# A change to a kernel

A Trainium2 kernel in raw Bass. Each change is traced through the code before it is run; then its result is given, and at the end why.

## The inputs

From the reference program:

~~~python
D_MODEL = 1024
BATCH = 1
SEQ = 256
DEPTH = 2
DEC_BATCH = 8
DEC_SEQ = 4
PAST_LEN = 1024
PAGE_SIZE = 128
HG_HEADS = 4
HG_DIM = 128
HG_WIDTH = HG_HEADS * HG_DIM
SSM_HEADS = 8
SSM_HEAD_DIM = 64
SSM_WIDTH = SSM_HEADS * SSM_HEAD_DIM
SSM_GROUPS = 2
SSM_STATE = 128
SSM_CONV = 4
SSM_CONV_DIM = SSM_WIDTH + 2 * SSM_GROUPS * SSM_STATE
ATT_WINDOWS = (128, 512, 2048)
ATT_DILATIONS = (1, 4, 16)
ATT_N_GROUPS = 3
ATT_HEADS = 4
ATT_HEAD_DIM = 64
ATT_WIDTH = ATT_HEADS * ATT_HEAD_DIM
ATT_KEYS = 128
ATT_BLOCK = 128
ATT_SCALE = ATT_HEAD_DIM ** -0.5
SCAN_CHUNK = 64
OFF_HG = 0
OFF_SSM = OFF_HG + 4 * HG_WIDTH
OFF_ATT = OFF_SSM + SSM_WIDTH + SSM_CONV_DIM + SSM_HEADS
OFF_GATE = OFF_ATT + ATT_N_GROUPS * 3 * ATT_WIDTH
N_IN = OFF_GATE + 3 * D_MODEL
D_FF = 11 * D_MODEL // 4
N_EXPERTS = 8
TOP_K = 2
D_FF_EXPERT = 7 * D_MODEL // 2
N_DENSE = (DEPTH + 1) // 2
N_MOE = DEPTH // 2
EPS = 1e-6
kernel_name = 'hybrid_hgrn2_ssd_dilated_decoder_step'
~~~

The reference program's inputs, by name, type and shape:

~~~text
x_prompt: float32 [1, 256, 1024]
x_sample: float32 [8, 4, 1024]
state_hgrn: float32 [2, 8, 4, 128, 128]
state_ssm: float32 [2, 8, 8, 64, 128]
state_conv: float32 [2, 8, 3, 1024]
cache_kv_w128: float32 [2, 8, 128, 2, 4, 64]
cache_kv_w512: float32 [2, 8, 512, 2, 4, 64]
cache_kv_w2048: float32 [2, 8, 1024, 2, 4, 64]
w_in: float32 [2, 1024, 8968]
mix_norm: float32 [2, 1024]
hgrn_lb_logits: float32 [2, 512]
hgrn_norm: float32 [2, 128]
ssm_conv_w: float32 [2, 4, 1024]
ssm_conv_b: float32 [2, 1024]
ssm_dt_bias: float32 [2, 8]
ssm_a_log: float32 [2, 8]
ssm_d: float32 [2, 8]
ssm_norm: float32 [2, 512]
att_q_norm: float32 [2, 3, 64]
att_k_norm: float32 [2, 3, 64]
w_out_hgrn: float32 [2, 512, 1024]
w_out_ssm: float32 [2, 512, 1024]
w_out_att: float32 [2, 256, 1024]
w_o: float32 [2, 1024, 1024]
ffn_norm: float32 [2, 1024]
w_ffn_up: float32 [1, 1024, 5632]
w_ffn_down: float32 [1, 2816, 1024]
w_router: float32 [1, 1024, 8]
w_moe_up: float32 [1, 8, 1024, 7168]
w_moe_down: float32 [1, 8, 3584, 1024]
~~~

## The kernel

This version passes the check below. Parts that the changes do not touch are left out, as marked.

~~~python
from contextlib import ExitStack
import concourse.bass as bass
from concourse import mybir
F32 = mybir.dt.float32
I32 = mybir.dt.int32
U32 = mybir.dt.uint32
ALU = mybir.AluOpType
ACT = mybir.ActivationFunctionType
AX = mybir.AxisListType
P = 128
D = 1024
KT = D // P
TP, DB, DS = 256, 8, 4
TS = DB * DS
T = TP + TS
DEPTH = 2
# ... lines 17 to 19 left out
TAIL = CONV - 1
NEXP = 8
# ... lines 22 to 32 left out
BLK = [(0, 128), (128, 128), (256, 32)]
LEVELS = [1, 2, 4, 8, 16, 32, 64, 128]
PADW = TAIL + TP
PADT = PADW + DB * (TAIL + DS)
CW = PADT - TAIL
SLAB = 2048
RING = 4
# ... lines 40 to 45 stand in the diff
NS_HG, NS_SSM, NS_AG, NS_OUT, NS_WO = 8, 6, 21, 5, 4
N_PROJ = 2 * (NS_HG + NS_SSM + NS_AG)
# ... lines 48 to 71 left out
def hybrid_decoder(nc, x_prompt, x_sample, state_hgrn, state_ssm, state_conv, cache_kv_w128, cache_kv_w512,
# ... lines 73 to 78 left out
    with ctx:
        def sb(name, shape, dt=F32):
            return ctx.enter_context(nc.sbuf_tensor(name, shape, dt))
        def sem(name):
            return ctx.enter_context(nc.semaphore(name))
        mem = sb("mem", [P, 18816 + 16384 + RING * SLAB])
        arena = mem[:, 0:18816]
        over = mem[:, 18816:18816 + 16384]
        ring = mem[:, 18816 + 16384:18816 + 16384 + RING * SLAB]
        slot = [ring[:, i * SLAB:(i + 1) * SLAB] for i in range(RING)]
        xT = sb("xT", [P, KT, T])
# ... lines 90 to 92 left out
        eslot = [mem[:, MOE0 + i * ESLAB:MOE0 + (i + 1) * ESLAB] for i in range(MRING)]
        def view(base, at, *shape):
            n = 1
            for s in shape:
                n *= s
            v = base[:, at:at + n]
            if len(shape) == 2:
                v = v.rearrange("p (a b) -> p a b", a=shape[0])
            elif len(shape) == 3:
                v = v.rearrange("p (a b c) -> p a b c", a=shape[0], b=shape[1])
            return v
# ... lines 104 to 156 left out
        whole = [view(arena, 4608, 9, 256), view(arena, 6912, 9, 256), view(hflat, 0, 9, 256),
                 view(arena, 11520, 9, 256), view(arena, 13824, 9, 256), view(arena, 16128, 9, 256)]
# ... lines 159 to 165 left out
        pT2 = view(arena, 9216 + 5 * P, 4, P)
        pTn = view(arena, 9216 + 9 * P, AG, P)
# ... lines 168 to 183 stand in the diff
        top = view(arena, 10008, 3, NEXP)
# ... lines 185 to 196 stand in the diff
        rounds = arena[0:1, 10832:10833].bitcast(I32)
        rstd = arena[:, 10836:10836 + T]
        assert 10836 + T <= MOE0
# ... lines 200 to 217 left out
        reset = sb("reset", [P, T])
# ... lines 219 to 225 stand in the diff
        hv = sb("hv", [SH, DEPTH, 3])
        wdt = sb("wdt", [P, KT, SH])
        dskip = sb("dskip", [P, DEPTH, 4])
# ... lines 229 to 232 left out
        bank = [ctx.enter_context(nc.psum_tensor(f"bank{i}", [P, 512], F32)) for i in range(8)]
        signals = {name: sem(name) for name in PER | FFN_PER}
        raised = dict.fromkeys(PER | FFN_PER, 0)
        def at(name, L, k=1):
            return signals[name], L * PER[name] + k
        def at_norm(name, L, which, k=1):
# ... lines 239 to 247 left out
        bank_filled = [sem(f"bank_filled{i}") for i in range(8)]
        bank_drained = [sem(f"bank_drained{i}") for i in range(8)]
        slab_in = [sem(f"slab_in{i}") for i in range(RING)]
        st_out = sem("st_out")
        ident_ready, consts_ready, vecs_in, x_in = map(sem, ("ident_ready", "consts_ready", "vecs_in", "x_in"))
        lb_ready, wdt_in, cstate_in, stored = map(sem, ("lb_ready", "wdt_in", "cstate_in", "stored"))
# ... lines 254 to 262 left out
        jobs, fills = {}, [0] * 8
        def job(key, b):
            assert key not in jobs, key
            jobs[key] = (b, fills[b])
            fills[b] += 1
# ... lines 268 to 400 left out
        for L in range(DEPTH):
            job(("vecs", L), 4)
        for L in range(DEPTH):
            job(("dskip", L), 4)
        for L in range(DEPTH):
            plan_mixer(L)
            if L == 0:
# ... lines 408 to 415 stand in the diff
        def drained(key):
            b, n = jobs[key]
            return bank_drained[b], n + 1
        def psum(key):
            return bank[jobs[key][0]]
# ... lines 421 to 462 left out
        for L in range(DEPTH):
            plan_slabs(L)
        first_slab = [0, NS_MIX + NS_DENSE]
        def slab(n, nr, w):
# ... lines 467 to 485 stand in the diff
            loop_raised[name] += 1
            return loop_signals[name], 1
        def expert(r, e):
            return r * NEXP + e
        def advance(eng, *names):
            for name in names:
                eng.sem_inc(loop_signals[name], LOOP[name])
        eslabs = []
        for part in ("A", "B"):
            steps = [(0, 2), (2, 2), (4, 2), (6, 2)] if part == "A" else [(0, 3), (3, 3), (6, 2)]
# ... lines 496 to 500 left out
        slab_here = [sem(f"slab_here{i}") for i in range(MRING)]
# ... lines 502 to 513 left out
        def _(sp):
# ... lines 515 to 524 left out
            def store(dst, src):
                sp.dma_start(dst, src).then_inc(stored, 16)
                stores[0] += 1
# ... lines 528 to 543 left out
            for L in range(DEPTH):
# ... lines 545 to 621 left out
                for g, dst in enumerate((p_kv128, p_kv512, p_kv2048)):
                    for b in range(2):
                        if g == 0 and b == 0:
                            continue
                        r = dst[L, 0].rearrange("w two h d -> w (two h d)")
                        store(r[(b * P if g else 0):(b * P if g else 0) + P, :], kvtok[:, b, g, :])
# ... lines 628 to 641 stand in the diff
                        if n >= MRING:
# ... lines 643 to 648 stand in the diff
                            w = 4 * (FA if kind[1] == "A" else FB)
# ... lines 650 to 660 stand in the diff
                sp.wait_ge(s0_in[i], 16 * 4 * DEPTH)
                sp.wait_ge(h0_in[i], 16 * 4 * DEPTH)
        @block.gpsimd
        def _(pool):
            count = [0]
            def step(ins):
                count[0] += 1
                ins.then_inc(pool_order, 1)
                pool.wait_ge(pool_order, count[0])
# ... lines 670 to 672 left out
            gp = nc.gpsimd
# ... lines 674 to 724 left out
            for L in range(DEPTH):
# ... lines 726 to 771 left out
                for m in range(KT):
                    for br in range(2):
# ... lines 774 to 779 stand in the diff
            opened = [0] * 8
            n_slab = [0]
            def open_bank(key):
                b, n = jobs[key]
                assert opened[b] == n, key
                opened[b] += 1
                if n > 0:
                    pe.wait_ge(bank_drained[b], n)
                return bank[b]
            def close_bank(ins, key):
                ins.then_inc(bank_filled[jobs[key][0]], 1)
            def put(out, lhsT, rhs, start=True, stop=True):
                return mm(out, lhsT, rhs, start=start, stop=stop, skip_group_check=True)
            def turn(out, in_):
                k, m = in_.shape
                if m == P:
                    return nc.tensor.transpose(out, in_, ident[0:k, 0:k])
                return put(out, in_, ident[0:k, 0:k])
# ... lines 798 to 836 left out
            def token_rows(key, src, blk, tiles, fourfold=True):
                t0, n = BLK[blk]
# ... lines 839 to 1279 left out
            def mixer(L):
# ... lines 1281 to 1333 left out
                        sample_heads(L, pair - 1)
# ... lines 1335 to 1340 stand in the diff
                    w = take_slab(KT, 256)
# ... lines 1342 to 1355 left out
            def router_tile(m):
                if m == 0:
                    pe.wait_ge(w_router_in, 16)
# ... lines 1359 to 1361 left out
                pe.wait_ge(router_x, m + 1)
# ... lines 1363 to 1367 left out
                pe.wait_ge(router_sq, m + 1)
# ... lines 1369 to 1373 left out
                for b, (t0, n) in enumerate(BLK):
                    key = ("htok", b, m // 4)
                    rows = open_bank(key) if m % 4 == 0 else psum(key)
# ... lines 1377 to 1379 left out
            def dense(L):
# ... lines 1381 to 1397 left out
                for m in range(KT):
                    acc = open_bank(("down", L, m))
                    for half in range(2):
                        w = take_slab(h, P)
                        for k in range(h):
                            if m == 0:
                                pe.wait_ge(*drained(("up", L, half * h + k, 1)))
# ... lines 1405 to 1417 left out
            pe.wait_ge(vecs_in, 16 * 14 * DEPTH)
            for L in range(DEPTH):
                acc = open_bank(("vecs", L))
                ins = turn(acc[:, 0:V_N], arena[0:V_N, 3 * D + P * L:3 * D + P * L + P])
                close_bank(ins, ("vecs", L))
            for L in range(DEPTH):
# ... lines 1424 to 1431 stand in the diff
                for c in range(b + 1):
                    rows = P if c < b else n
                    to = ones[0:P, 0:n] if c < b else causal[0:n, 0:n]
                    put(acc[0:n, 8 * b:8 * b + 8], to, chosen[0:rows, c, :], b == 0, False)
# ... lines 1436 to 1481 stand in the diff
                        kind, k0, nk = eslabs[n]
                        f = FA if kind[1] == "A" else FB
                        pe.wait_ge(*eslab_in(it, n))
                        w = eslab_view(n)
                        for i in range(nk):
                            k = k0 + i
                            strips = w[:, i, :].rearrange("p (j q c) -> p q j c", q=4, c=32)
# ... lines 1489 to 1495 stand in the diff
                        pe.wait_ge(*eslab_in(it, n))
                        w = eslab_view(n)
                        for i in range(4):
                            t = 4 * c + i
                            for b in range(TT):
                                for o in range(4):
                                    ins = put(bank[y_bank[b // 2]][32 * o:32 * o + 32, 256 * (b % 2):256 * (b % 2) + 256],
# ... lines 1503 to 1522 stand in the diff
                    for n in range(8, 11):
                        slab_product(n, gate_bank)
# ... lines 1525 to 1563 stand in the diff
            def step(ins):
                count[0] += 1
                ins.then_inc(act_order, 1)
                act.wait_ge(act_order, count[0])
# ... lines 1568 to 1573 left out
            def empty(ins, key):
                ins.then_inc(bank_drained[jobs[key][0]], 1)
                act.wait_ge(*drained(key))
            def fn(out, in_, f, **kw):
                return nc.scalar.activation(out, in_, f, **kw)
            def copy_out(out, key, src):
                act.wait_ge(*filled(key))
                empty(fn(out, src, ACT.Copy), key)
# ... lines 1582 to 1844 left out
            for L in range(DEPTH):
                vr = arena[:, 3 * D + P * L:3 * D + P * L + P]
                rows = [(V_MIX, mix_norm[L].rearrange("(a p) -> a p", p=P)),
# ... lines 1848 to 1866 left out
            for L in range(DEPTH):
# ... lines 1868 to 1871 left out
                empty(fn(vecs[:, L, V_SN:V_N], psum(key)[:, V_SN:V_N], ACT.Copy), key)
            for L in range(DEPTH):
# ... lines 1874 to 1884 stand in the diff
                ins.then_inc(router_sq, 1)
                act.wait_ge(router_sq, m + 1)
                if m == 5:
                    token_copies(0)
            step(fn(t_ln[:, 0:1], eps[:, :], ACT.Ln))
            key = ("sums", 0)
# ... lines 1891 to 1897 stand in the diff
            token_copies(1)
            act.wait_ge(top_apart, 1)
# ... lines 1900 to 1915 stand in the diff
                        ex, f, n = (exA, FA, done_after["gA"]) if part == "A" else (exB, FB, done_after["gB"])
                        act.wait_ge(*lat("m_slab", it, n))
# ... lines 1918 to 1938 stand in the diff
            ve = nc.vector
            def step(ins):
                count[0] += 1
                ins.then_inc(dve_order, 1)
                dve.wait_ge(dve_order, count[0])
# ... lines 1944 to 1946 left out
            def empty(ins, key):
                ins.then_inc(bank_drained[jobs[key][0]], 1)
                dve.wait_ge(*drained(key))
            def tt(out, a, b, op):
                return ve.tensor_tensor(out, a, b, op)
# ... lines 1952 to 1978 left out
            def hgrn_inputs(L):
# ... lines 1980 to 1998 left out
                dst = xpad[:, :, PADW:PADT].rearrange("p m (b c) -> p m b c", b=DB)[:, :, :, 0:TAIL]
# ... lines 2000 to 2279 left out
            def mixer(L):
# ... lines 2281 to 2343 left out
                    sample_heads(L, pair)
# ... lines 2345 to 2352 stand in the diff
                    say(tt(gates[:, m, :], gates[:, m, :], gates[:, 16 + m, :], ALU.add), "mixed_ready", L, m + 1)
                for m in range(KT):
# ... lines 2355 to 2363 left out
                    if L == DEPTH - 1:
                        g = V_FFN + m
                        ins = ve.tensor_scalar(hT[:, m, :], xT[:, m, :], vecs[:, L, g:g + 1], None, ALU.mult)
                        ins.then_inc(router_x, 1)
                        dve.wait_ge(router_x, m + 1)
# ... lines 2369 to 2484 left out
            step(tt(pick, iota[:, 0:NEXP].unsqueeze(1).unsqueeze(1).to_broadcast([P, 3, 2, NEXP]),
                    topf[:, :, 0:2].unsqueeze(3).to_broadcast([P, 3, 2, NEXP]), ALU.is_equal))
# ... lines 2487 to 2557 stand in the diff
                        ex, f, k0 = (exA, FA, 0) if part == "A" else (exB, FB, TT)
                        for b in range(TT):
                            x = ex[:, b, :]
                            dve.wait_ge(*lat("m_exp", it, k0 + b + 1))
                            sigmoid_times(x, x, bank[b][:, 0:f]).then_inc(*lup("m_gated"))
                    def hidden(part):
                        ex, f, k0 = (exA, FA, 0) if part == "A" else (exB, FB, TT)
                        dve.wait_ge(*lat("m_gated", it, k0 + TT))
                        dve.wait_ge(*lat("m_slab", it, done_after["u" + part]))
                        for b in range(TT):
                            halved(ex[:, b, :], ex[:, b, :], bank[3 + b][:, 0:f], ALU.mult).then_inc(*lup("m_hid"))
                        t0 = 0 if part == "A" else 4 * FA // P
                        for b in range(TT):
# ... lines 2571 to 2597 stand in the diff
        'cache_kv_w2048', 'w_in', 'mix_norm', 'hgrn_lb_logits', 'hgrn_norm', 'ssm_conv_w', 'ssm_conv_b',
# ... lines 2599 to 2604 left out
def kernel(**inputs):
# ... lines 2606 to 2611 left out
    for name in _INS:
        a = _np.ascontiguousarray(inputs[name])
        arrays[f"in_{name}_dram"] = a
        args.append(nc.dram_tensor(f"in_{name}_dram", a.shape, _mybir.dt.from_np(a.dtype), kind="ExternalInput").ap())
    for i, shape in enumerate(_OUTS):
        args.append(nc.dram_tensor(f"out_{i}_dram", shape, _mybir.dt.float32, kind="ExternalOutput").ap())
# ... lines 2618 to 2620 left out
~~~

## The check

Each version is built for the chip and then run in the instruction-level simulator with its race detector on. The run must end, and the outputs must be finite and agree with the reference within bounds. A version can fail by a data race, a semaphore race, a deadlock, NaN or inf, wrong values, a read of memory that it has not written, or a refusal by the build. The simulator fills memory that was never written with NaN and refuses most reads of bytes that still belong to an earlier tile.

## Change 1, to the kernel above

~~~diff
--- before.py
+++ after.py
@@ -40,6 +40,7 @@
 ESLAB = 4608
 MRING = 7
 CAP = 96
+OFF_END = 8192.0
 TT = CAP // 32
 FA, FB = 512, 384
 V_MIX, V_FFN, V_CW, V_CB, V_SN, V_HN, V_LB, V_QN, V_KN, V_N = 0, 8, 16, 48, 56, 60, 61, 65, 68, 71
@@ -168,16 +169,17 @@
         om = [view(over, 2304 + 512 * i, 2, 256) for i in range(2)]
         assert 14592 + AG * 4 * P == 16128 and NKEY + AG * P <= 1400
         qsq = yall[:, 4:8, :]
-        yrows = view(arena, 0, 3, D)
-        htok = view(arena, 6912, 3, D)
         xsq = view(arena, 4608, KT, T)
         hidT = view(arena, 0, TT, FE // P, 32)
-        PM_GAP = 10280 - 3456
-        Pm = [view(arena, 3456 + PM_GAP * i, 3, CAP) for i in range(2)]
-        Pm_pair = arena[:, 3456:3456 + 2 * PM_GAP].rearrange("p (e x) -> p e x", e=2)
-        Pc = view(arena, 3744, 3, TT, P)
-        Cm = view(arena, 4896, TT, T)
-        exB = view(arena, 5760, TT, FB)
+        hraw = view(arena, 3456, KT * CAP)
+        htok = view(arena, 6912, 3, D)
+        htokv = view(arena, 6912, 3, 4, KT * 32)
+        xrow = [xT[:, :, :].rearrange("p k t -> p (k t)")[:, D * b:D * b + D] for b in range(2)]
+        xrow.append(view(arena, 5888, D))
+        ylo = [eslot[0][:, 0:D], eslot[0][:, D:2 * D], eslot[1][:, 0:D]]
+        yhi = [eslot[0][:, 2 * D:3 * D], eslot[0][:, 3 * D:4 * D], eslot[1][:, D:2 * D]]
+        exB = view(arena, 4224, TT, FB)
+        assert 4224 + TT * FB <= 5888
         exA = view(hflat, 0, TT, FA)
         yb = view(hflat, TT * FA, TT, 256)
         lg = view(arena, 9984, 3, NEXP)
@@ -185,12 +187,16 @@
         topi = view(arena, 10032, 3, NEXP).bitcast(U32)
         topf = view(arena, 10056, 3, NEXP)
         chosen = view(arena, 10096, 3, NEXP)
-        comb = view(arena, 10120, 3, NEXP)
-        rank = view(arena, 10148, 3, NEXP)
-        rw = view(arena, 10176, 4, 3)
-        t_ln, t_rstd, t_root = (arena[:, 10192 + 4 * i:10195 + 4 * i] for i in range(3))
-        pick = view(arena, 10208, 3, 2, NEXP)
-        spread = view(arena, 10568, 3, NEXP)
+        rw = view(arena, 10120, 4, 3)
+        t_ln, t_rstd = (arena[:, 10132 + 4 * i:10135 + 4 * i] for i in range(2))
+        pick = view(arena, 10140, 3, 2, NEXP)
+        prod = view(arena, 10188, 3, 2, NEXP)
+        two = lambda i: view(arena, 10236 + 6 * i, 3, 2)
+        order2, first_slot, rank2, near, place, weight2, masked = (two(i) for i in range(7))
+        slot_row = two(7).bitcast(I32)
+        hi_7, hi_at = arena[:, 10284:10287], arena[:, 10287:10290]
+        slot_early, slot_late = arena[:, 10290:10293].bitcast(I32), arena[:, 10293:10296].bitcast(I32)
+        lo_a, lo_b = arena[:, 10296:10299], arena[:, 10299:10302]
         route = arena[:, 9984:10592]
         rcount = arena[0:1, 10764:10768]
         wr = view(arena, 10768, KT, NEXP)
@@ -219,7 +225,7 @@
         iota = sb("iota", [P, P])
         steps = sb("steps", [P, 5 * T])
         dts = steps[0:SH, :].rearrange("p (i t) -> p i t", i=5)
-        hg = [view(arena, 2688, KT, CAP), view(steps, 0, KT, CAP)]
+        hg = [view(arena, 2688, TT, KT, 32), view(steps, 0, TT, KT, 32)]
         kb_half = [v[0:64, 5:9, :] for v in whole] + [view(steps[0:64, :], 0, 4, 256), view(over[0:64, :], 1280, 4, 256)]
         vecs = sb("vecs", [P, DEPTH, V_N])
         lb = sb("lb", [P, DEPTH, 2, 4])
@@ -408,8 +414,8 @@
                 plan_dense(L)
         job(("rank", 0), 4)
         for b in range(3):
-            job(("y", b, 0), (0, 2, 0)[b])
-            job(("y", b, 1), (1, 7, 1)[b])
+            for k in range(2):
+                job(("xrow", b, k), ((5, 6), (7, 3), (0, 1))[b][k])
         def filled(key):
             b, n = jobs[key]
             return bank_filled[b], n + 1
@@ -467,19 +473,27 @@
             return slot[n % RING][:, 0:nr * w].rearrange("p (k n) -> p k n", k=nr)
         def tail4(v):
             return v.rearrange("p (b i) -> p b i", i=DS)
-        def load_rounds(eng):
+        xslots = nc.dram_tensor("xslots", (NEXP * CAP, D), F32).ap()
+        yslots = nc.dram_tensor("yslots", (NEXP * CAP, D), F32).ap()
+        def slots_of(v, e):
+            return [v[CAP * e:CAP * e + CAP, 256 * q:256 * q + 256].rearrange("(p b) c -> p b c", b=TT) for q in range(4)]
+        def load_rounds(eng, end):
             eng.wait_ge(rounds_ready, 1)
-            return eng.value_load(rounds, min_val=1, max_val=-(-T // CAP))
+            eng.reg_load(end, rounds)
         block = ctx.enter_context(nc.Block())
-        LOOP = dict(m_pick=1, m_sel=1, m_gathered=2, m_hg=4, m_turned=1, m_weights=TT, m_scattered=8, m_added=8,
-                    m_slab=21, m_exp=2 * TT, m_gated=2 * TT, m_hid=2 * TT, m_hidT=2 * TT, m_y=2)
+        LOOP = dict(m_hgT=1, m_slab=21, m_exp=2 * TT, m_gated=2 * TT, m_hid=2 * TT, m_hidT=2 * TT, m_y=2)
         loop_signals = {name: sem(name) for name in LOOP}
         loop_raised = dict.fromkeys(LOOP, 0)
-        (htok_zeroed, w_router_in, rounds_ready, rank_moved, dve_loop, top_apart, top_exp, chosen_ready, router_x,
-         router_sq, token_rstd) = map(
-            sem, ("htok_zeroed", "w_router_in", "rounds_ready", "rank_moved", "dve_loop", "top_apart", "top_exp",
-                  "chosen_ready", "router_x", "router_sq", "token_rstd"))
-        NDVE = 4 * NEXP + 7
+        (w_router_in, rounds_ready, dve_loop, top_apart, top_exp, chosen_ready, router_x, router_sq, token_rstd) = map(
+            sem, ("w_router_in", "rounds_ready", "dve_loop", "top_apart", "top_exp", "chosen_ready", "router_x",
+                  "router_sq", "token_rstd"))
+        (x_seeded, tok_half0, tok_half1, slots_ready, x_scattered, x_here, y_out, y_added, out_stored,
+         pool_step) = map(
+            sem, ("x_seeded", "tok_half0", "tok_half1", "slots_ready", "x_scattered", "x_here", "y_out", "y_added",
+                  "out_stored", "pool_step"))
+        lo_here = [sem(f"lo_here{b}") for b in range(3)]
+        hi_here = [sem(f"hi_here{b}") for b in range(3)]
+        NDVE = 9
         def lat(name, it, k):
             return loop_signals[name], (it + 1) * LOOP[name] + k
         def lup(name):
@@ -628,14 +642,18 @@
                 for g, dst in enumerate((s_kv128, s_kv512, s_kv2048)):
                     store(dst[L].rearrange("b i two h d -> (b i) (two h d)"), kvtok[0:TS, 2, g, :])
                 kv_out[L] = stores[0]
+                if L == 0:
+                    for i in range(3):
+                        sp.dma_start(xslots[TP * i:TP * i + TP, :], x_prompt[0]).then_inc(x_seeded, 16)
+                    sp.dma_start(yslots[CAP * (NEXP - 1):CAP * NEXP, :], x_prompt[0, 0:CAP, :]).then_inc(x_seeded, 16)
             weights_until(len(slabs) - 1)
             sp.wait_ge(*filled(("oT", DEPTH - 1)))
             sp.dma_start(wr, w_router[0].rearrange("(k p) e -> p k e", p=P)).then_inc(w_router_in, 16)
             weights_until(len(slabs))
             up_v = w_moe_up[0].rearrange("e (k p) n -> p e k n", p=P)
             down_v = w_moe_down[0].rearrange("e (k p) n -> p e k n", p=P)
-            nr = load_rounds(sp)
-            with sp.Fori(0, nr) as r:
+            end = sp.alloc_register("sp_rounds")
+            with sp.Fori(0, end) as r:
                 for e in range(NEXP):
                     it = expert(r, e)
                     for n, (kind, k0, nk) in enumerate(eslabs):
@@ -643,6 +661,8 @@
                             sp.wait_ge(*eslab_used(it, n - MRING))
                         else:
                             sp.wait_ge(*eslab_used(it - 1, n - MRING + len(eslabs)))
+                        if e == 0 and n == 4:
+                            sp.wait_ge(x_scattered, 96 * (r + 1))
                         if kind == "d":
                             src = down_v[:, e, k0:k0 + nk, :]
                         else:
@@ -650,11 +670,12 @@
                             col0 = (FE if kind[0] == "u" else 0) + (0 if kind[1] == "A" else 4 * FA)
                             src = up_v[:, e, k0:k0 + nk, col0:col0 + w]
                         sp.dma_start(eslab_view(n), src).then_inc(slab_here[n % MRING], 16)
-            for b, (t0, n) in enumerate(BLK):
-                dst = y_prompt[0, t0:t0 + n, :] if t0 < TP else y_sample.rearrange("b i d -> (b i) d")
-                for k in range(2):
-                    sp.wait_ge(*drained(("y", b, k)))
-                store(dst, yrows[0:n, b, :])
+                    if e == 1:
+                        load_rounds(sp, end)
+                for b, (t0, n) in enumerate(BLK):
+                    dst = y_prompt[0, t0:t0 + n, :] if t0 < TP else y_sample.rearrange("b i d -> (b i) d")
+                    sp.wait_ge(y_added, 6 * r + 4 + b)
+                    sp.dma_start(dst, xrow[b][0:n, :]).then_inc(out_stored, 16)
             sp.wait_ge(stored, 16 * stores[0])
             sp.wait_ge(st_out, 16 * 2 * DEPTH)
             for i in range(2):
@@ -774,6 +795,43 @@
                         pool.wait_ge(*drained(("out", L, br, m)))
                     say(gp.tensor_tensor(gates[:, m, :], gates[:, m, :], gates[:, 8 + m, :], ALU.add),
                         "two_summed", L, m + 1)
+            def put_rows(dst, slots, src):
+                return gp.indirect_dma_start(dst, bass.IndirectOffsetOnAxis(ap=slots, axis=0), src, None,
+                                             bounds_check=last_row, oob_is_err=False)
+            def get_rows(dst, slots, src):
+                return gp.indirect_dma_start(dst, None, src, bass.IndirectOffsetOnAxis(ap=slots, axis=0),
+                                             bounds_check=last_row, oob_is_err=False)
+            pool.wait_ge(token_rstd, 1)
+            pool.wait_ge(tok_half0, 3)
+            for b, (t0, n) in enumerate(BLK):
+                half = htokv[0:n, b, :, 0:P]
+                step(gp.tensor_tensor(half, half, t_rstd[0:n, b:b + 1].unsqueeze(2).to_broadcast([n, 4, P]), ALU.mult))
+            pool.wait_ge(tok_half1, 3)
+            pool.wait_ge(x_seeded, 64)
+            last_row = pool.alloc_register("last_row")
+            pool.reg_mov(last_row, NEXP * CAP - 1)
+            end = pool.alloc_register("pool_rounds")
+            with pool.Fori(0, end) as r:
+                pool.wait_ge(slots_ready, r + 1)
+                pool.sem_inc(pool_step, 1)
+                for b, (t0, n) in enumerate(BLK):
+                    for k in range(2):
+                        put_rows(xslots, slot_row[0:n, b, k:k + 1], htok[0:n, b, :]).then_inc(x_scattered, 16)
+                load_rounds(pool, end)
+                last = expert(r, NEXP - 1)
+                pool.wait_ge(y_out, 64 * last)
+                pool.wait_ge(*lat("m_slab", last, 16))
+                pool.sem_inc(pool_step, 1)
+                for b, (t0, n) in enumerate(BLK):
+                    get_rows(ylo[b][0:n, :], slot_row[0:n, b, 0:1], yslots).then_inc(lo_here[b], 16)
+                    get_rows(yhi[b][0:n, :], slot_early[0:n, b:b + 1], yslots).then_inc(hi_here[b], 16)
+                for b in range(3):
+                    pool.wait_ge(hi_here[b], 32 * r + 16)
+                    pool.sem_inc(pool_step, 1)
+                pool.wait_ge(y_out, 64 * last + 64)
+                pool.sem_inc(pool_step, 1)
+                for b, (t0, n) in enumerate(BLK):
+                    get_rows(yhi[b][0:n, :], slot_late[0:n, b:b + 1], yslots).then_inc(hi_here[b], 16)
         @block.tensor
         def _(pe):
             mm = nc.tensor.matmul
@@ -1335,6 +1393,8 @@
                 sample_heads(L, 3)
                 pe.wait_ge(*drained(("att_o", L, 1)))
                 pe.wait_ge(*drained(("oT", L)))
+                if L == DEPTH - 1:
+                    pe.sem_inc(loop_signals["m_slab"], 16)
                 n_slab[0] += 4
                 proj_slab(L, [("out", L, 2, m) for m in range(KT)], 2, yall[:, 8:10, :])
                 for s in range(NS_WO):
@@ -1424,8 +1484,17 @@
                 mixer(L)
                 if L == 0:
                     dense(L)
+            def turn_rows(b):
+                t0, n = BLK[b]
+                for k in range(2):
+                    acc = open_bank(("xrow", b, k))
+                    for i in range(4):
+                        ins = turn(acc[0:n, P * i:P * i + P], xT[:, 4 * k + i, t0:t0 + n])
+                    close_bank(ins, ("xrow", b, k))
             pe.wait_ge(*drained(("wo", 1, KT - 1)))
-            advance(pe, "m_slab")
+            pe.sem_inc(loop_signals["m_slab"], LOOP["m_slab"] - 16)
+            turn_rows(0)
+            turn_rows(1)
             acc = open_bank(("rank", 0))
             pe.wait_ge(chosen_ready, 1)
             for b, (t0, n) in enumerate(BLK):
@@ -1436,46 +1505,15 @@
             for b, (t0, n) in enumerate(BLK):
                 ins = put(acc[0:1, 32:32 + NEXP], ones[0:n, 0:1], chosen[0:n, b, :], False, b == 2)
             close_bank(ins, ("rank", 0))
-            for k in range(6):
-                pe.wait_ge(*drained(("htok", k // 2, k % 2)))
+            turn_rows(2)
+            for b in range(3):
+                for k in range(2):
+                    pe.wait_ge(*drained(("xrow", b, k)))
+            pe.wait_ge(*drained(("htok", 2, 1)))
             pe.wait_ge(*drained(("rank", 0)))
-            advance(pe, "m_gathered", "m_turned", "m_scattered")
             gate_bank, up_bank, y_bank = (0, 1, 2), (3, 4, 5), (6, 7)
-            nr = load_rounds(pe)
-            def gather(it, banks, m0):
-                for i in range(2 * len(banks)):
-                    m = m0 + i
-                    acc = bank[banks[i // 2]][:, 2 * CAP * (i % 2):2 * CAP * (i % 2) + 2 * CAP]
-                    for b in range(3):
-                        ins = put(acc.rearrange("p (e c) -> p e c", e=2), htok[:, b, P * m:P * m + P],
-                                  Pm_pair[:, :, CAP * b:CAP * b + CAP], b == 0, b == 2)
-                    if i % 2:
-                        ins.then_inc(*lup("m_gathered"))
-            def gather_most(it):
-                pe.wait_ge(*lat("m_pick", it, 2))
-                pe.wait_ge(*lat("m_gated", it, 0))
-                gather(it, (0, 1, 2), 0)
-            def gather_rest(it):
-                pe.wait_ge(*lat("m_hg", it, 2))
-                gather(it, (0,), 6)
-            scatter_bank = up_bank + y_bank[0:1]
-            def scatter(it, j):
-                if j == 0:
-                    pe.wait_ge(*lat("m_weights", it, TT))
-                    pe.wait_ge(*lat("m_hid", it, 2 * TT))
-                    pe.wait_ge(*lat("m_y", it, 2))
-                for b in range(TT):
-                    for q in range(4):
-                        if j == 1 and b == 0:
-                            pe.wait_ge(*lat("m_added", it, q + 1))
-                        r = slice(32 * q, 32 * q + 32)
-                        ins = put(bank[scatter_bank[q]][:, 0:T], yb[r, b, P * j:P * j + P], Cm[r, b, :],
-                                  b == 0, b == TT - 1)
-                        if b == TT - 1:
-                            ins.then_inc(*lup("m_scattered"))
-            with pe.Fori(0, nr) as r:
-                gather_most(expert(r, 0))
-                gather_rest(expert(r, 0))
+            end = pe.alloc_register("pe_rounds")
+            with pe.Fori(0, end) as r:
                 for e in range(NEXP):
                     it = expert(r, e)
                     def slab_product(n, out):
@@ -1489,7 +1527,7 @@
                             for b in range(TT):
                                 for q in range(4):
                                     acc = bank[out[b]][32 * q:32 * q + 32, 0:f].rearrange("t (j c) -> t j c", c=32)
-                                    ins = put(acc, hg[e % 2][:, k, 32 * b:32 * b + 32], strips[:, q], k == 0, k == KT - 1)
+                                    ins = put(acc, hg[e % 2][:, b, k, :], strips[:, q], k == 0, k == KT - 1)
                         ins.then_inc(*lup("m_slab"))
                     def slab_down(n):
                         c = eslabs[n][1] // 4
@@ -1503,20 +1541,11 @@
                                               hidT[:, b, t, :], w[:, i, 256 * o:256 * o + 256],
                                               t == 0 and b % 2 == 0, t == 27)
                         ins.then_inc(*lup("m_slab"))
-                    if e % 2 == 0:
-                        pe.wait_ge(*lat("m_hg", it, 8))
+                    pe.wait_ge(*lat("m_hgT", it, 1))
+                    pe.wait_ge(*lat("m_gated", it - 1, 2 * TT))
                     for n in range(4):
                         slab_product(n, gate_bank)
-                        if n < 2 and e > 0:
-                            scatter(it - 1, n)
-                        if n == 2:
-                            pe.wait_ge(*lat("m_sel", it, 1))
-                            for b in range(TT):
-                                pe.wait_ge(*lat("m_added", it - 1, 5 + b))
-                                for tb, (t0, nt) in enumerate(BLK):
-                                    ins = turn(bank[up_bank[b]][:, t0:t0 + nt], Pc[0:nt, tb, b, :])
-                            ins.then_inc(*lup("m_turned"))
-                    pe.wait_ge(*lat("m_weights", it, TT))
+                    pe.wait_ge(*lat("m_hid", it - 1, 2 * TT))
                     for n in range(4, 8):
                         slab_product(n, up_bank)
                     pe.wait_ge(*lat("m_gated", it, TT))
@@ -1525,39 +1554,14 @@
                     pe.wait_ge(*lat("m_hid", it, TT))
                     for n in range(11, 14):
                         slab_product(n, up_bank)
-                    pe.wait_ge(*lat("m_added", it - 1, 8))
+                    pe.wait_ge(*lat("m_y", it - 1, 2))
                     pe.wait_ge(*lat("m_hidT", it, TT))
                     for n in range(14, 21):
                         slab_down(n)
-                        if n == 15 and e % 2 and e < NEXP - 1:
-                            gather_most(it + 1)
-                        if n == 18 and e % 2 and e < NEXP - 1:
-                            gather_rest(it + 1)
                         if n == 17:
                             pe.wait_ge(*lat("m_hidT", it, 2 * TT))
-                last = expert(r, NEXP - 1)
-                scatter(last, 0)
-                scatter(last, 1)
-            def turn_out(b, tiles):
-                t0, n = BLK[b]
-                for m in tiles:
-                    c = P * (m % 4)
-                    ins = turn(psum(("y", b, m // 4))[0:n, c:c + P], xT[:, m, t0:t0 + n])
-                    if m == 3:
-                        close_bank(ins, ("y", b, 0))
-                if tiles[-1] == KT - 1:
-                    close_bank(ins, ("y", b, 1))
-            pe.wait_ge(*lat("m_added", expert(nr - 1, NEXP - 1), 4))
-            for b in range(2):
-                for k in range(2):
-                    open_bank(("y", b, k))
-                turn_out(b, range(0, KT, 2))
-            pe.wait_ge(*lat("m_added", expert(nr - 1, NEXP - 1), 8))
-            for b in range(2):
-                turn_out(b, range(1, KT, 2))
-            for k in range(2):
-                open_bank(("y", 2, k))
-            turn_out(2, range(KT))
+                    if e == 0:
+                        load_rounds(pe, end)
         @block.scalar
         def _(act):
             count = [0]
@@ -1874,11 +1878,21 @@
                 mixer(L)
                 if L == 0:
                     dense(L)
-            act.wait_ge(htok_zeroed, 1)
             def token_copies(half):
                 for b, (t0, n) in enumerate(BLK):
                     key = ("htok", b, half)
-                    copy_out(htok[0:n, b, 512 * half:512 * half + 512], key, psum(key)[0:n, :])
+                    act.wait_ge(*filled(key))
+                    out = htokv[0:n, b, :, P * half:P * half + P].rearrange("t g (k f) -> t k g f", k=4)
+                    src = psum(key)[0:n, :].rearrange("t (k g f) -> t k g f", k=4, g=4)
+                    if half:
+                        ins = fn(out, src, ACT.Copy, scale=t_rstd[0:n, b:b + 1])
+                        ins.then_inc(tok_half1, 1)
+                        act.wait_ge(tok_half1, b + 1)
+                    else:
+                        ins = fn(out, src, ACT.Copy)
+                        ins.then_inc(tok_half0, 1)
+                        act.wait_ge(tok_half0, b + 1)
+                    act.sem_inc(bank_drained[jobs[key][0]], 1)
             for m in range(KT):
                 act.wait_ge(*drained(("wo", 1, m)))
                 ins = fn(xsq[:, m, :], xT[:, m, :], ACT.Square)
@@ -1891,7 +1905,6 @@
             act.wait_ge(*filled(key))
             step(fn(t_ln[:, 0:2], psum(key)[:, 0:2], ACT.Ln, scale=1.0 / D, bias=eps[:, :]))
             empty(fn(t_ln[0:TS, 2:3], psum(key)[0:TS, 2:3], ACT.Ln, scale=1.0 / D, bias=eps[0:TS, :]), key)
-            step(fn(t_root, t_ln, ACT.Exp, scale=0.5))
             ins = fn(t_rstd, t_ln, ACT.Exp, scale=-0.5)
             ins.then_inc(token_rstd, 1)
             act.wait_ge(token_rstd, 1)
@@ -1900,16 +1913,23 @@
             ins = fn(rw[:, 0, :], rw[:, 0, :], ACT.Exp)
             ins.then_inc(top_exp, 1)
             act.wait_ge(top_exp, 1)
-            advance(act, "m_hg", "m_exp", "m_y")
-            nr = load_rounds(act)
-            def gathered_out(it):
-                for i in range(4):
-                    act.wait_ge(*lat("m_gathered", it, i + 1))
-                    src = bank[i % 3][:, 0:4 * CAP].rearrange("p (m e c) -> p m e c", m=2, e=2)
-                    for x in range(2):
-                        fn(hg[x][:, 2 * i:2 * i + 2, :], src[:, :, x, :], ACT.Copy).then_inc(*lup("m_hg"))
-            with act.Fori(0, nr) as r:
-                gathered_out(expert(r, 0))
+            act.wait_ge(*filled(("xrow", 2, 1)))
+            for b, (t0, n) in enumerate(BLK):
+                for k in range(2):
+                    key = ("xrow", b, k)
+                    copy_out(xrow[b][0:n, 512 * k:512 * k + 512], key, psum(key)[0:n, :])
+            advance(act, "m_exp", "m_y")
+            end = act.alloc_register("act_rounds")
+            def load_rows(e):
+                for q, src in enumerate(slots_of(xslots, e)):
+                    act.dma_start(hraw[32 * q:32 * q + 32, :].rearrange("p (b c) -> p b c", b=TT), src).then_inc(x_here, 16)
+            def store_rows(e):
+                for q, dst in enumerate(slots_of(yslots, e)):
+                    act.dma_start(dst, yb[32 * q:32 * q + 32, :, :]).then_inc(y_out, 16)
+            with act.Fori(0, end) as r:
+                act.wait_ge(x_scattered, 96 * (r + 1))
+                act.wait_ge(*lat("m_hgT", expert(r, 0) - 1, 1))
+                load_rows(0)
                 for e in range(NEXP):
                     it = expert(r, e)
                     def gate_exp(part):
@@ -1918,21 +1938,20 @@
                         act.wait_ge(*lat("m_hidT", it - 1, TT if part == "A" else 2 * TT))
                         for b in range(TT):
                             fn(ex[:, b, :], bank[b][:, 0:f], ACT.Tanh, scale=0.5).then_inc(*lup("m_exp"))
-                    act.wait_ge(*lat("m_turned", it, 1))
-                    for b in range(TT):
-                        fn(Cm[:, b, :], bank[3 + b][:, 0:T], ACT.Copy).then_inc(*lup("m_weights"))
+                    if e < NEXP - 1:
+                        act.wait_ge(*lat("m_hgT", it, 1))
+                        load_rows(e + 1)
                     gate_exp("A")
                     gate_exp("B")
-                    if e % 2 and e < NEXP - 1:
-                        gathered_out(it + 1)
-                    act.wait_ge(*lat("m_scattered", it - 1, 8))
+                    if e == 0:
+                        load_rounds(act, end)
                     act.wait_ge(*lat("m_slab", it, done_after["d"]))
                     yf = yb.rearrange("p b n -> p (b n)")
                     fn(yf[:, 0:512], bank[6][:, :], ACT.Copy).then_inc(*lup("m_y"))
                     fn(yf[:, 512:768], bank[7][:, 0:256], ACT.Copy).then_inc(*lup("m_y"))
-            for b, (t0, n) in enumerate(BLK):
-                key = ("y", b, 0)
-                copy_out(yrows[0:n, b, 0:512], key, psum(key)[0:n, :])
+                    act.wait_ge(*lat("m_y", it, 2))
+                    store_rows(e)
+                    act.wait_ge(y_out, 64 * it + 64)
         @block.vector
         def _(dve):
             count = [0]
@@ -2345,8 +2364,6 @@
                 sample_output(L)
                 if L == DEPTH - 1:
                     step(ve.memset(route, 0.0))
-                    ve.memset(htok[:, 2, :], 0.0).then_inc(htok_zeroed, 1)
-                    dve.wait_ge(htok_zeroed, 1)
                 for m in range(KT):
                     gated(2, m)
                     dve.wait_ge(*at("two_summed", L, m + 1))
@@ -2487,71 +2504,73 @@
             ins = tt(chosen, pick[:, :, 0, :], pick[:, :, 1, :], ALU.add)
             ins.then_inc(chosen_ready, 1)
             dve.wait_ge(chosen_ready, 1)
+            step(tt(order2[:, :, 0], topf[:, :, 0], topf[:, :, 1], ALU.min))
+            step(tt(order2[:, :, 1], topf[:, :, 0], topf[:, :, 1], ALU.max))
+            step(tt(pick, iota[:, 0:NEXP].unsqueeze(1).unsqueeze(1).to_broadcast([P, 3, 2, NEXP]),
+                    order2.unsqueeze(3).to_broadcast([P, 3, 2, NEXP]), ALU.is_equal))
+            step(ve.tensor_scalar(first_slot, order2, float(CAP), OFF_END - 1, ALU.mult, ALU.add))
+            step(ve.tensor_scalar(hi_7, order2[:, :, 1], float(NEXP - 1), OFF_END, ALU.is_equal, ALU.mult))
             e1, den, p1, p2 = (rw[:, i, :] for i in range(4))
             step(tt(e1, top[:, :, 1], top[:, :, 0], ALU.subtract))
             dve.wait_ge(token_rstd, 1)
             ins = tt(e1, e1, t_rstd, ALU.mult)
             ins.then_inc(top_apart, 1)
             dve.wait_ge(top_apart, 1)
-            for i in range(2):
-                step(ve.memset(Pm[i][:, 2, :], 0.0))
+            def to_slots(step, done):
+                step(ve.tensor_scalar(near, rank2, 1.0, None, ALU.is_ge))
+                step(ve.scalar_tensor_tensor(near, rank2, float(CAP), near, ALU.is_le, ALU.mult))
+                step(tt(place, rank2, first_slot, ALU.add))
+                step(ve.scalar_tensor_tensor(slot_row, near, -OFF_END, place, ALU.mult, ALU.add))
+                step(tt(hi_at, place[:, :, 1], hi_7, ALU.add))
+                step(ve.scalar_tensor_tensor(slot_early, near[:, :, 1], -OFF_END, hi_at, ALU.mult, ALU.add))
+                step(ve.scalar_tensor_tensor(hi_at, place[:, :, 1], OFF_END, hi_7, ALU.add, ALU.subtract))
+                ins = ve.scalar_tensor_tensor(slot_late, near[:, :, 1], -OFF_END, hi_at, ALU.mult, ALU.add)
+                ins.then_inc(slots_ready, 1)
+                dve.wait_ge(slots_ready, done)
             key = ("rank", 0)
             dve.wait_ge(*filled(key))
-            step(tt(rank[:, 0:2, :], psum(key)[:, 0:16].rearrange("p (b e) -> p b e", b=2), chosen[:, 0:2, :], ALU.mult))
-            step(tt(rank[0:TS, 2, :], psum(key)[0:TS, 16:24], chosen[0:TS, 2, :], ALU.mult))
+            step(tt(prod[:, 0:2], psum(key)[:, 0:16].rearrange("p (b e) -> p b e", b=2).unsqueeze(2)
+                    .to_broadcast([P, 2, 2, NEXP]), pick[:, 0:2], ALU.mult))
+            step(tt(prod[0:TS, 2], psum(key)[0:TS, 16:24].unsqueeze(1).to_broadcast([TS, 2, NEXP]), pick[0:TS, 2], ALU.mult))
+            step(ve.tensor_reduce(rank2, prod, AX.X, ALU.add))
+            to_slots(step, 1)
             empty(ve.tensor_reduce(rcount[:, 0:1], psum(key)[0:1, 32:32 + NEXP], AX.X, ALU.max), key)
             step(ve.tensor_scalar(rcount[:, 1:2], rcount[:, 0:1], float(CAP), 1.0, ALU.is_gt, ALU.add))
             step(ve.scalar_tensor_tensor(rcount[:, 2:3], rcount[:, 0:1], 2.0 * CAP, rcount[:, 1:2], ALU.is_gt, ALU.add))
             ins = ve.tensor_copy(rounds, rcount[:, 2:3])
             ins.then_inc(rounds_ready, 1)
             dve.wait_ge(rounds_ready, 1)
-            advance(dve, "m_pick", "m_sel", "m_weights", "m_gated", "m_hid", "m_hidT", "m_added")
-            nr = load_rounds(dve)
-            def add_scattered(it):
-                for j in range(2):
-                    for q in range(4):
-                        m = 2 * q + j
-                        dve.wait_ge(*lat("m_scattered", it, 4 * j + q + 1))
-                        tt(xT[:, m, :], xT[:, m, :], bank[3 + q][:, 0:T], ALU.add).then_inc(*lup("m_added"))
-            with dve.Fori(0, nr) as r:
+            dve.wait_ge(top_exp, 1)
+            step(ve.tensor_scalar(den, e1, 1.0, None, ALU.add))
+            step(ve.reciprocal(p1, den))
+            step(tt(p2, p1, e1, ALU.mult))
+            step(tt(lo_a, topf[:, :, 0], topf[:, :, 1], ALU.is_lt))
+            step(tt(lo_b, topf[:, :, 0], topf[:, :, 1], ALU.is_gt))
+            step(tt(e1, lo_a, p1, ALU.mult))
+            step(tt(den, lo_b, p2, ALU.mult))
+            step(tt(weight2[:, :, 0], e1, den, ALU.add))
+            step(tt(e1, lo_b, p1, ALU.mult))
+            step(tt(den, lo_a, p2, ALU.mult))
+            step(tt(weight2[:, :, 1], e1, den, ALU.add))
+            for b in range(3):
+                dve.wait_ge(*drained(("xrow", b, 1)))
+            advance(dve, "m_hgT", "m_gated", "m_hid", "m_hidT")
+            end = dve.alloc_register("dve_rounds")
+            def add_expert(r, b, k, rows):
+                n = BLK[b][1]
+                ve.scalar_tensor_tensor(xrow[b][0:n, :], rows[b][0:n, :], masked[0:n, b, k:k + 1], xrow[b][0:n, :],
+                                        ALU.mult, ALU.add).then_inc(y_added, 1)
+            with dve.Fori(0, end) as r:
                 order = [0]
                 def lstep(ins):
                     order[0] += 1
                     ins.then_inc(dve_loop, 1)
                     dve.wait_ge(dve_loop, r * NDVE + order[0])
-                def weights():
-                    dve.wait_ge(top_exp, 1)
-                    lstep(ve.tensor_scalar(den, e1, 1.0, None, ALU.add))
-                    lstep(ve.reciprocal(den, den))
-                    lstep(tt(p1, den, t_root, ALU.mult))
-                    lstep(tt(p2, p1, e1, ALU.mult))
-                    lstep(tt(comb, pick[:, :, 0, :], p1.unsqueeze(2).to_broadcast([P, 3, NEXP]), ALU.mult))
-                    lstep(tt(spread, pick[:, :, 1, :], p2.unsqueeze(2).to_broadcast([P, 3, NEXP]), ALU.mult))
-                    lstep(tt(comb, comb, spread, ALU.add))
-                def pick_slots(it, e):
-                    for b, (t0, n) in enumerate(BLK):
-                        ins = ve.tensor_scalar(Pm[e % 2][0:n, b, :], iota[0:n, 1:CAP + 1], rank[0:n, b, e:e + 1],
-                                               t_rstd[0:n, b:b + 1], ALU.is_equal, ALU.mult)
-                        if b < 2:
-                            lstep(ins)
-                    ins.then_inc(*lup("m_pick"))
-                    dve.wait_ge(*lat("m_pick", it, 1))
-                def pick_pair(it, e):
-                    dve.wait_ge(*lat("m_gathered", it - 1, 2))
-                    pick_slots(it, e)
-                    pick_slots(it + 1, e + 1)
-                def weigh_slots(it, e):
-                    dve.wait_ge(*lat("m_turned", it - 1, 1))
-                    for b, (t0, n) in enumerate(BLK):
-                        ins = ve.tensor_scalar(Pc[0:n, b, :, :].rearrange("p b (q t) -> p b q t", q=4),
-                                               Pm[e % 2][0:n, b, :].rearrange("p (b t) -> p b t", b=TT).unsqueeze(2)
-                                               .to_broadcast([n, TT, 4, 32]), comb[0:n, b, e:e + 1], None, ALU.mult)
-                        if b < 2:
-                            lstep(ins)
-                    ins.then_inc(*lup("m_sel"))
-                pick_pair(expert(r, 0), 0)
-                weights()
-                weigh_slots(expert(r, 0), 0)
+                def turn_expert(it, e):
+                    dve.wait_ge(x_here, 64 * (it + 1))
+                    ve.transpose(hg[e % 2].rearrange("p b k t -> p (b k t)"), hraw).then_inc(*lup("m_hgT"))
+                turn_expert(expert(r, 0), 0)
+                lstep(tt(masked, weight2, near, ALU.mult))
                 for e in range(NEXP):
                     it = expert(r, e)
                     def gate(part):
@@ -2571,27 +2590,25 @@
                             dve.wait_ge(*lat("m_hid", it, k0 + b + 1))
                             ve.transpose(hidT[:, b, t0:t0 + f // 32, :].rearrange("p j t -> p (j t)"), ex[:, b, :]
                                          ).then_inc(*lup("m_hidT"))
-                    if e > 0:
-                        add_scattered(it - 1)
                     gate("A")
-                    if e % 2 and e < NEXP - 1:
-                        pick_pair(it + 1, e + 1)
                     if e < NEXP - 1:
-                        weigh_slots(it + 1, e + 1)
+                        turn_expert(it + 1, e + 1)
                     hidden("A")
                     gate("B")
                     hidden("B")
+                    if e == 0:
+                        load_rounds(dve, end)
+                for b in range(3):
+                    dve.wait_ge(lo_here[b], 16 * (r + 1))
+                    add_expert(r, b, 0, ylo)
+                for b in range(3):
+                    dve.wait_ge(hi_here[b], 32 * (r + 1))
+                    dve.wait_ge(y_added, 6 * r + b + 1)
+                    add_expert(r, b, 1, yhi)
+                lstep(ve.tensor_scalar(rank2, rank2, float(-CAP), None, ALU.add))
+                to_slots(lstep, r + 2)
+                dve.wait_ge(out_stored, 48 * (r + 1))
                 assert order[0] == NDVE, order
-                add_scattered(expert(r, NEXP - 1))
-                dve.wait_ge(*lat("m_sel", expert(r, NEXP - 1), 1))
-                for b, (t0, n) in enumerate(BLK):
-                    ve.tensor_scalar(rank[0:n, b, :], rank[0:n, b, :], float(-CAP), None, ALU.add
-                                     ).then_inc(rank_moved, 1)
-                dve.wait_ge(rank_moved, r * 3 + 3)
-            for b, (t0, n) in enumerate(BLK):
-                key = ("y", b, 1)
-                dve.wait_ge(*filled(key))
-                empty(ve.tensor_copy(yrows[0:n, b, 512:1024], psum(key)[0:n, :]), key)
         assert raised == {k: DEPTH * v for k, v in PER.items()} | FFN_PER, raised
         assert loop_raised == {k: NEXP * v for k, v in LOOP.items()}, loop_raised
 _INS = ['x_prompt', 'x_sample', 'state_hgrn', 'state_ssm', 'state_conv', 'cache_kv_w128', 'cache_kv_w512',
~~~

### Trace

1. Hunks in order.
- Constants: `OFF_END = 8192.0`.
- Views: `Pm`, `Pc`, `Cm`, `yrows` go. New are `hraw`, `htokv`, `xrow`, `ylo`/`yhi` in `eslot[0:2]`, a moved `exB`, a repacked `route`, and reshaped `hg`.
- Jobs: `y` becomes `xrow`, on banks 5,6 / 7,3 / 0,1.
- DRAM `xslots` and `yslots`; `load_rounds` becomes `reg_load` inside the loop body; new `LOOP` and `NDVE=9`.
- SP: seeds, `x_scattered` wait, output store in the loop.
- Pool: half scaling, scatters, gathers.
- PE: early `m_slab` +16, `turn_rows`, expert loop without gather or scatter.
- ACT: permuted token copies, `xrow` copies, row loads and stores.
- DVE: slot arithmetic, weights, `turn_expert`, `add_expert`.

2. Do the views overlap? `hidT` is 0..2688, `hg[0]` 2688..3456, `hraw` 3456..4224, `exB` 4224..5376, `xrow[2]` 5888..6912, `htok` 6912..9984. In `route`: rw 10120..10132, t_ln 10132..10135, t_rstd 10136..10139, pick 10140..10188, prod 10188..10236, seven pairs to 10278, slot_row to 10284, the last names to 10302. All lie inside the memset 9984..10592. `xrow[2]` covers the end of `xsq`, but ACT writes it after `act.wait_ge(*filled(("xrow", 2, 1)))`, which PE raises after the sums matmuls. The same wait covers `xrow[0:2]` over `xT`: that is the last PE transpose, and DVE's `xT` reads precede `router_x`, which PE waited on. Disjoint or ordered.

3. Is the token layout right? The copy puts d = 128m+32g+f at 256g+32m+f. `load_rows` puts slot 3p+b, quarter q, at partition 32q+p, column 256b+32m+f. A 32x32 block transpose gives partition 32q+f, block (b,m), column p. PE reads `hg[e % 2][:, b, k, :]`, so partition 32q+f of tile k is feature 128k+32q+f, as the weights want. Down output for quarter o is partition 32o+t, block b, and `store_rows` writes slot 3t+b, columns 256o. Consistent.

4. Are the slots right? `first_slot` = 96e+8191, `place` = rank+96e+8191. Near gives 96e+rank-1. For early with expert 7, 8192 is added, so the index exceeds 767 and is skipped. For late with expert 7, near: place+8192-8192-8192, a real slot. For late with another expert: slot+8192, skipped. Not near: rank is at least -287, so place stays above 7900, skipped. All integers are far below 2^24. The lower expert is at most 6, so `ylo` never needs expert 7.

5. What do skipped rows leave? `ylo`/`yhi` keep slab 14 or 15 weights: 4096 columns of slot 0 and 2048 of slot 1 are used, and a four-row down slab of 1024 columns fills 4096. They are finite and `masked` is 0 there, so the product is 0. Empty `xslots` rows hold seeds: 3*256 = 768 rows, `x_seeded` 64 waited.

6. Can the gather hit a live weight slab? Pool waits `lat("m_slab", last, 16)`, so slabs 14 and 15 are consumed; slots 0 and 1 get no further slab in this round. SP reaches the next round only after `y_added` 6r+6. Both gathers into `yhi[b]` are separated by `hi_here` 32r+16. Closed.

7. Do early gathers race with expert 7's store? `y_out >= 64*last` covers experts 0..6. Expert 7's store may be in flight while early gathers run. Rows named by in-bounds indices lie below 672, the store writes 672..767, so bytes are disjoint. A detector that takes the whole `yslots` as source would object. How indirect sources are charged is not printed. Likewise the six scatters name distinct slots. A remaining risk.

8. Expert loop values. Advance gives m_hgT 1, m_y 2, m_gated 6, m_slab 16+5 = 21. it=0: `load_rows(0)` waits m_hgT 1, DVE waits x_here 64, raises 2; PE waits 2; ACT waits 2 and reloads `hraw`. Does `turn_expert(it+1)` overwrite an `hg` still read? It follows `gate("A")` of it, which needs PE's slab 3 of it, after all of it-1. At it=8, `hg[0]` was last read by it=6. Banks: 0..2 guarded by m_gated, 3..5 by m_hid, 6..7 by m_y. `yb` is reused after `y_out` 64*it+64.

9. Round end. y_added: k=0 gives 6r+1..3, k=1 waits 6r+b+1 and yields 6r+4+b, which SP waits. DVE then runs rank2 and `to_slots`: lsteps 1+1+7 = 9 = NDVE; slots_ready reaches r+2, Pool next waits r+2. Slot lists are rewritten after every gather landed (`lo_here`, `hi_here`), and the scatters landed before `x_here`. The `out_stored` wait 48(r+1) orders output rewriting. No cycle: slab 4's `x_scattered` wait depends on Pool, which depends on DVE's `to_slots`, before any slab.

10. Setup order. `pe.sem_inc(..., 16)` lets SP load slots 0 and 1 (waits 15 and 16) before the last projections. Whether `yall`, gates or DVE reads lie in mem there is in left-out lines; the choice of 16 limits it to two slots. PE's final waits drop five htok keys, but ACT drains `xrow` after every htok copy. ACT's xrow wait needs PE's `turn_rows(2)`, which needs `rank`, which needs `chosen_ready`; nothing in that chain waits on ACT's later work.

11. Loop bound: `end` is allocated and loaded only inside the body, on all five engines. If Fori tests at the bottom, the first trip runs and the loaded count (at least 1) decides. The old `min_val=1` suits that; a top test would read an unset register. The printed code does not settle it.

12. Engine legality: Pool touches SBUF only. Each DVE instruction has at most one PSUM input, as the Trainium skill demands. Row DMAs wait for full multiples of 16 before reuse, which the skill's DMA page asks for.

13. Weighing: arithmetic, counts and reuse close. The riskiest new access is the early gather beside expert 7's store, kept apart by disjoint rows under `y_out >= 64*last`; the early slot load and the in-loop bound are unprinted risks. The forecast is a pass, with a race as the main alternative.

Verdict before the run: it passes the check (chance of passing: 66 in 100).

### Result

The version passed the check. It also gave the right result on a Trainium2 chip.

## Why change 1 passed

A near version failed with a data race:

~~~text
RaceCondition: Single-core race (core 0)
WRITE(mem) without proper synchronization with prior op WRITE(mem) that updates hi_here0 to 16, but this WRITE only waited on hi_here0 >= 0. Both are SDMA packets (numbered per (queue, engine) ring, over the whole run, in the order their producers registered them): prior is packets on SWDGE queue 0 (qPoolDynamic) engines 0,1,2,3,4,5,6,7,8,9,10,11,12,13,14,15 (#7 on engine 0); current is packets on SWDGE queue 0 (qPoolDynamic) engines 0,1,2,3,4,5,6,7,8,9,10,11,12,13,14,15 (#12 on engine 0): same ring (engine 0), but no packet from #7 up to (not including) #12 carries DMB or WB, and a bit on the [cut]
[cut]
~~~

From that version to this one (the hunks that bear on the fault; 6 others are left out):

~~~diff
--- before.py
+++ after.py
@@ -817,10 +821,14 @@
                 last = expert(r, NEXP - 1)
                 pool.wait_ge(y_out, 64 * last)
+                pool.wait_ge(*lat("m_slab", last, 16))
+                pool.sem_inc(pool_step, 1)
                 for b, (t0, n) in enumerate(BLK):
-                    if b != 1:
-                        pool.wait_ge(*lat("m_slab", last, 15 + b // 2))
                     get_rows(ylo[b][0:n, :], slot_row[0:n, b, 0:1], yslots).then_inc(lo_here[b], 16)
                     get_rows(yhi[b][0:n, :], slot_early[0:n, b:b + 1], yslots).then_inc(hi_here[b], 16)
+                for b in range(3):
+                    pool.wait_ge(hi_here[b], 32 * r + 16)
+                    pool.sem_inc(pool_step, 1)
                 pool.wait_ge(y_out, 64 * last + 64)
+                pool.sem_inc(pool_step, 1)
                 for b, (t0, n) in enumerate(BLK):
                     get_rows(yhi[b][0:n, :], slot_late[0:n, b:b + 1], yslots).then_inc(hi_here[b], 16)
~~~

The place most easily broken is `yhi[b]`, which two gathers fill in each round: one by `slot_early`, one by `slot_late`, both issued by Pool. The version holds because `pool.wait_ge(hi_here[b], 32 * r + 16)` stands between them for each `b`, so the early gather's full 16 has arrived before the late one is issued.

The near version lacked that wait. Its message names a prior write that raises `hi_here0` to 16 and a later write that waited only on `hi_here0 >= 0`. Counting one packet per gather or scatter from #0, six scatters take #0 to #5, and the early gather for `b = 0` is #7. The late one is #12, so the pair fits exactly. The `y_out` wait orders the late gather after expert 7's store, not after the early gather.

The rule comes from the message (same ring, no barrier between the packets) and agrees with the Trainium skill's DMA page: sharing a queue does not order writes; the completion semaphore does.

By the slot arithmetic the in-range rows of the two gathers are disjoint, since only the late list takes expert 7. The checker evidently charges the destination anyway. Whether the near version would do harm on a chip is not run. The other printed differences (the moved `m_slab` wait and the `pool_step` increments) are not what this message reports; six more hunks are not printed.

The trace in hindsight. The forecast was right. Step 6 decided it: "Both gathers into `yhi[b]` are separated by `hi_here` 32r+16", the very wait the near version lacked. Step 13 ranked another access, the early gather beside expert 7's store, as riskiest; the printed failure was at `yhi[0]`.

False: step 11, "`end` is allocated and loaded only inside the body"; `alloc_register` stands before `Fori`, and only `load_rounds` is inside. Step 12, "Pool touches SBUF only"; its indirect DMAs also move `xslots` and `yslots` in DRAM.

The other counts recompute: 9 lsteps, 768 slots, indices below 672, place at least 7904. The pass settles, for this run, the doubts of steps 7, 10 and 11. Steps 10 and 11 rested on left-out lines or unprinted loop behaviour.

To carry over. When a change issues two gathers from one queue into the same SBUF buffer, check for a wait on the first one's full completion count before the second is issued, even if their index lists pick different rows.
